# A change to a kernel

A Trainium2 kernel in raw Bass. Each change is traced through the code before it is run; then its result is given, and at the end why.

## The inputs

From the reference program:

~~~python
D_MODEL = 1024
BATCH = 1
SEQ = 512
DEPTH = 2
CHUNK = 64
N_META = 16
D_FF = 2816
N_BRANCH = 3
BRANCH_W = 512
RW_HEADS = 8
RW_HEAD = 64
RW_LORA_W = 64
RW_LORA_A = 64
RW_LORA_G = 128
RW_COLS = 3 * BRANCH_W + RW_LORA_W + RW_LORA_A + RW_LORA_G
RW_GN_EPS = 64e-5
ML_HEADS = 4
ML_HEAD = 128
ML_CONV = 4
ML_CHUNK = 64
ML_COLS = 4 * BRANCH_W + 2 * ML_HEADS
DSA_HEADS = 8
DSA_HEAD = 64
DSA_LATENT = 128
IDX_HEADS = 8
IDX_HEAD = 64
TOPK_MAX = 256
QBLOCK = 128
DSA_COLS = BRANCH_W + DSA_LATENT + IDX_HEADS * IDX_HEAD + IDX_HEAD + IDX_HEADS
GATE_COLS = N_BRANCH * D_MODEL
N_IN = RW_COLS + ML_COLS + DSA_COLS + GATE_COLS
NORM_EPS = 1e-6
kernel_name = "hybrid_rwkv7_mlstm_dsa_macaron_encoder"
_drawn_inputs = setup_inputs
def setup_inputs(seed: int = 0) -> dict:
    key = jax.random.key(seed)
    ks = iter(jax.random.split(key, 32))
    f32 = jnp.float32
    def nrm(shape, scale):
        return jax.random.normal(next(ks), shape, f32) * scale
    return {
        "x": nrm((BATCH, SEQ, D_MODEL), 1.0),
        "meta_tokens": nrm((N_META, D_MODEL), 1.0),
        "norm_gain": 1.0 + nrm((DEPTH, 6, D_MODEL), 0.02),
        "ffn_w_in": nrm((DEPTH, 2, D_MODEL, 2 * D_FF), D_MODEL ** -0.5),
        "ffn_w_out": nrm((DEPTH, 2, D_FF, D_MODEL), D_FF ** -0.5),
        "w_in": nrm((DEPTH, D_MODEL, N_IN), D_MODEL ** -0.5),
        "rw_mu": jax.random.uniform(next(ks), (DEPTH, RW_COLS), f32),
        "rw_w0": jnp.linspace(-6.5, -1.5, BRANCH_W, dtype=f32) + nrm((DEPTH, BRANCH_W), 0.1),
        "rw_w_up": nrm((DEPTH, RW_LORA_W, BRANCH_W), RW_LORA_W ** -0.5),
        "rw_a0": nrm((DEPTH, BRANCH_W), 0.1),
        "rw_a_up": nrm((DEPTH, RW_LORA_A, BRANCH_W), RW_LORA_A ** -0.5),
        "rw_g_up": nrm((DEPTH, RW_LORA_G, BRANCH_W), RW_LORA_G ** -0.5),
        "rw_k_k": 0.85 + nrm((DEPTH, BRANCH_W), 0.02),
        "rw_k_a": 1.0 + nrm((DEPTH, BRANCH_W), 0.02),
        "rw_r_k": nrm((DEPTH, RW_HEADS, RW_HEAD), 0.1),
        "rw_gn_gain": 1.0 + nrm((DEPTH, BRANCH_W), 0.02),
        "rw_gn_bias": nrm((DEPTH, BRANCH_W), 0.02),
        "ml_conv_w": nrm((DEPTH, ML_CONV, 2 * BRANCH_W), ML_CONV ** -0.5),
        "ml_conv_b": nrm((DEPTH, 2 * BRANCH_W), 0.02),
        "ml_i_bias": nrm((DEPTH, ML_HEADS), 0.1),
        "ml_f_bias": jnp.linspace(3.0, 6.0, ML_HEADS, dtype=f32) + nrm((DEPTH, ML_HEADS), 0.1),
        "ml_norm_gain": 1.0 + nrm((DEPTH, BRANCH_W), 0.02),
        "dsa_kv_norm": 1.0 + nrm((DEPTH, DSA_LATENT), 0.02),
        "dsa_w_uk": nrm((DEPTH, DSA_HEADS, DSA_HEAD, DSA_LATENT), DSA_HEAD ** -0.5),
        "dsa_w_uv": nrm((DEPTH, DSA_HEADS, DSA_LATENT, DSA_HEAD), DSA_LATENT ** -0.5),
        "w_branch": nrm((DEPTH, N_BRANCH, BRANCH_W, D_MODEL), BRANCH_W ** -0.5),
        "w_out": nrm((DEPTH, D_MODEL, D_MODEL), D_MODEL ** -0.5),
    }
def setup_inputs(seed=0):
    import zlib
    import numpy as np
    out = dict(_drawn_inputs(seed))
    spreads = {}
    factors = {'rw_k_k': 3.073,
     'rw_gn_gain': 2.938,
     'ml_conv_b': 2.812,
     'ml_i_bias': 64.0,
     'ml_norm_gain': 2.836,
     'dsa_kv_norm': 3.766}
    for name, (base, spread) in spreads.items():
        noise = np.random.default_rng([zlib.crc32(name.encode()), seed]).standard_normal(out[name].shape)
        drawn = base * np.exp(spread * noise) if base else spread * noise
        out[name] = __import__('jax').numpy.asarray(drawn.astype(out[name].dtype))
    for name, factor in factors.items():
        out[name] = (out[name] * factor).astype(out[name].dtype)
    return out
~~~

## The kernel

This version passes the check below. Parts that the changes do not touch are left out, as marked.

~~~python
import math
from contextlib import ExitStack
import numpy as np
import concourse.bass as bass
from concourse import mybir
F32 = mybir.dt.float32
F32R = mybir.dt.float32r
ALU = mybir.AluOpType
ACT = mybir.ActivationFunctionType
AX = mybir.AxisListType.X
ds = bass.ds
P = 128
D_MODEL, SEQ, N_META, DEPTH, D_FF = 1024, 512, 16, 2, 2816
T = SEQ + N_META
H2 = T // 2
KD = D_MODEL // P
# ... lines 17 to 20 left out
C_DSA = RW_COLS + ML_COLS
C_KIDX = C_DSA + BW + P + 512
C_GATE = C_KIDX + 64 + 8
# ... lines 24 to 27 left out
GC = 3
# ... lines 29 to 31 left out
FILL, TAKEN, NEG = -3.0e38, -3.3e38, -1.0e30
DECAY = -math.exp(-0.5)
G_NORM, G_CONVW, G_CONVB, G_MU, G_W0, G_A0, G_KK, G_KA, G_RK, G_GG, G_GB, G_MLN, G_KVN = (
# ... lines 35 to 37 left out
T_MQ, T_MK, T_MV, T_MO = 14, 18, 22, 26
T_DQ, T_CKV, T_QI = 30, 34, 35
# ... lines 40 to 45 stand in the diff
    def __call__(self, ins):
        self.n += 1
# ... lines 48 to 56 left out
def build_program(nc, x, meta_tokens, norm_gain, ffn_w_in, ffn_w_out, w_in, rw_mu, rw_w0, rw_w_up,
# ... lines 58 to 61 left out
    with ctx:
# ... lines 63 to 67 left out
        def S(name):
            if name not in named:
                if len(named) == len(signals):
                    signals.append(sem(f"signal{len(signals)}"))
                named[name] = signals[len(named)]
            return named[name]
# ... lines 74 to 76 left out
        PS = ctx.enter_context(nc.psum_tensor("PS", [P, 8, 512], F32))
        h = sb(ctx, "h", [P, KD, T])
        fo = sb(ctx, "fo", [P, KD, T])
        uh = sb(ctx, "u_high", [P, KD, T], F32R)
        ul = sb(ctx, "u_low", [P, KD, T], F32R)
        ssq = nc.alloc_sbuf_tensor_at("ssq", [P, 3, T], F32, offset=nc.sbuf_base - 3 * T * 4)
# ... lines 83 to 90 left out
        rs = sb(ctx, "rs", [P, T])
# ... lines 92 to 94 left out
        act_evac, dve_evac = sem("act_evac"), sem("dve_evac")
# ... lines 96 to 99 left out
        def exact(dst, wh, wl, xh, xl, first, final):
            nc.tensor.matmul(dst, wh, xh, start=first, stop=False)
            nc.tensor.matmul(dst, wh, xl, start=False, stop=False)
            return nc.tensor.matmul(dst, wl, xh, start=False, stop=final)
# ... lines 104 to 128 left out
        def halves(ap):
            return ap.rearrange("p (a n) -> p a n", a=2)
        class Params:
            def __init__(self, st):
                self.pa = sb(st, "pa", [P, P])
                self.pb = sb(st, "pb", [P, P])
            def load(self, sp, l):
                pa, pb = self.pa, self.pb
                come = S("params_come")
                sp.dma_start(pa[0:48, :], norm_gain[ds(l, 1)].rearrange("a g (k p) -> (a g k) p", p=P)).then_inc(come, 16)
                sp.dma_start(pa[48:80, :], ml_conv_w[ds(l, 1)].rearrange("a g (k p) -> (a g k) p", p=P)
                             ).then_inc(come, 16)
                sp.dma_start(pa[80:88, :], ml_conv_b[ds(l, 1)].rearrange("a (k p) -> (a k) p", p=P)).then_inc(come, 16)
                at = 0
                for src in (rw_mu, rw_w0, rw_a0, rw_k_k, rw_k_a, None, rw_gn_gain, rw_gn_bias,
                            ml_norm_gain, dsa_kv_norm):
                    if src is None:
                        sp.dma_start(pb[at:at + 4, :], rw_r_k[ds(l, 1)].rearrange(
                            "a (k b) p -> (a k) (b p)", b=2)).then_inc(come, 16)
                        at += 4
                        continue
                    n = src.shape[-1] // P
                    sp.dma_start(pb[at:at + n, :], src[ds(l, 1)].rearrange("a (k p) -> (a k) p", p=P)
                                 ).then_inc(come, 16)
                    at += n
                assert at == G_END - G_MU
            def turn(self, pe, bank):
                pe.wait_ge(S("params_come"), 13 * 16)
                nc.tensor.transpose(bank[:, 0:G_MU], self.pa[0:G_MU, :], ident[0:G_MU, 0:G_MU])
                n = G_END - G_MU
                nc.tensor.transpose(bank[:, G_MU:G_END], self.pb[0:n, :], ident[0:n, 0:n]
                                    ).then_inc(S("params_turned"), 1)
            def out(self, v, bank):
                v.wait_ge(S("params_turned"), 1)
                nc.vector.tensor_copy(prm[:], bank[:, 0:G_END]).then_inc(S("params"), 1)
# ... lines 164 to 230 left out
        class Lead:
            def __init__(self, st, ring, pre, banks, later):
                self.ring, self.pre, self.later = ring, pre, later
                self.rq = sb(st, "rq", [P, 2, 8])
                self.idle = PS[:, banks[2], 0:P]
                self.sums = PS[:, banks[0]]
                self.wide_sums = PS[:, banks[0]:banks[0] + 2, 0:H2]
                self.spread = PS[:, banks[1]:banks[1] + 2].rearrange("p a n -> p (a n)")[:, 0:T]
# ... lines 239 to 284 left out
            def tensor_post(self, pe):
                self.column_sums(ssq[:, 2], True, False)
                self.column_sums(ssq[:, 1], False, True).then_inc(S("summed"), 1)
# ... lines 288 to 290 left out
            def tensor_square(self, pe, k):
                pe.wait_ge(S("squares"), k + 1)
                if not self.later:
                    self.column_sums(self.ring[k % 2], k == 0, k == KD - 1).then_inc(S("h_summed"), 1)
# ... lines 295 to 308 left out
            def vector(self, v):
# ... lines 310 to 320 left out
                for k in range(KD):
                    own(nc.vector.tensor_tensor(fo[:, k], fo[:, k], self.spread, ALU.mult))
                    nc.vector.tensor_tensor(h[:, k], h[:, k], fo[:, k], ALU.add).then_inc(S("h_new"), 1)
# ... lines 324 to 330 left out
                if self.later:
                    own(nc.vector.tensor_scalar(halves(rs[:]), self.wide_sums, 1.0 / D_MODEL, EPS, ALU.mult, ALU.add))
                    v.sem_inc(S("sums_read"), 1)
                    nc.vector.reciprocal(rs[:], rs[:]).then_inc(S("recip"), 1)
# ... lines 335 to 337 left out
                def subtract(k):
# ... lines 339 to 350 left out
        def phase_post_norm(st):
            lead = Lead(st, None, None, (4, 6, 0), False)
            with nc.Block() as block:
# ... lines 354 to 359 left out
                @block.vector
# ... lines 361 to 390 stand in the diff
                sg = sb(st, "sg", [P, 2, T])
                hid = sb(st, "hid", [P, 2, T])
                wi = ffn_w_in[ds(l, 1), which].rearrange("a (k p) n -> p (a k) n", p=P)
                wo = ffn_w_out[ds(l, 1), which].rearrange("a (k p) n -> p (a k) n", p=P)
                NI = KF // 2
                NIN = 2 * 2 * KF
# ... lines 397 to 405 stand in the diff
                        def load(n, r, src):
                            sp.wait_ge(S("split"), n + 1)
                            sp.sem_inc(S("asked"), 1)
                            sp.dma_start(W[:, r, 0:src.shape[1]], src).then_inc(landed[r], 16)
                        sp.sem_inc(S("split"), R)
# ... lines 411 to 417 stand in the diff
                                for q in range(2):
                                    load(8 * i + 2 * s + q, (2 * s + q) % R, wi[:, 4 * q:4 * q + 4, ds(c, P)])
                        for u in range(NOUT):
                            (k0, nk), c = PARTS[u % len(PARTS)], u // len(PARTS) * P
                            load(NIN + u, u % R, wo[:, k0:k0 + nk, c:c + P])
                    @block.gpsimd
                    def _(g):
                        def low(n, r, nk):
                            g.wait_ge(S("high"), n + 1)
                            g.sem_inc(S("pool_passed"), 1)
                            g.tensor_tensor(WL[:, r, 0:nk], W[:, r, 0:nk], WH[:, r, 0:nk].bitcast(F32), ALU.subtract
                                            ).then_inc(S("split"), 1)
                        with g.Fori(0, NI) as i:
# ... lines 431 to 433 left out
                            low(NIN + u, u % R, PARTS[u % len(PARTS)][1])
# ... lines 435 to 443 stand in the diff
                        def tile(i, s):
# ... lines 445 to 449 left out
                        pe.sem_inc(S("unit_done"), R)
# ... lines 451 to 466 left out
                        for u in range(NOUT):
                            m, (k0, nk) = u // len(PARTS), PARTS[u % len(PARTS)]
                            pe.wait_ge(S("split"), NIN + u + 1 + R)
                            if k0 == 0:
# ... lines 471 to 473 left out
                                    pe.wait_ge(S("out_put"), m - 3)
# ... lines 475 to 483 stand in the diff
                            pe.wait_ge(S("out_put"), KD - 3)
                            nextp.turn(pe, PS[:, 0])
# ... lines 486 to 489 left out
                    def _(act):
                        def high(n, turn, r, nk):
                            act.wait_ge(landed[r], 16 * turn + 16)
                            act.wait_ge(S("unit_done"), n + 1)
                            act.sem_inc(S("act_passed"), 1)
# ... lines 495 to 501 stand in the diff
                        lead.scalar(act, first_high)
                        high(7, 1, 3, 4)
                        silu(0, 0)
                        with act.Fori(1, NI) as i:
# ... lines 506 to 512 left out
                        for u in range(NOUT):
# ... lines 514 to 517 left out
                            if u >= 9 and u % 6 == 3:
                                out.put(act, u // 6 - 1, R + NIN + u - 3)
                        out.put(act, KD - 1, R + NIN + NOUT)
                    @block.vector
                    def _(v):
                        lead.vector(v)
                        v.wait_ge(S("rs"), 1)
# ... lines 525 to 548 stand in the diff
                        out.add(v)
                        if nextp:
                            v.wait_ge(S("gs"), 1)
                            nextp.out(v, PS[:, 0])
            clear()
# ... lines 554 to 560 stand in the diff
            yl = sb(st, "y_low", [P, 4, T], F32R)
            part = sb(st, "part", [P, 2, T])
            gt = sb(st, "gt", [P, 4, T])
            wv = w_in[ds(l, 1)].rearrange("a (k p) n -> p (a k) n", p=P)
            wo = w_out[ds(l, 1)].rearrange("a (k p) n -> p (a k) n", p=P)
            wb = w_branch[ds(l, 1)].rearrange("a g (k p) n -> p (a g k) n", p=P)
            units = [("b", 0, m, 0) for m in range(KD)]
            for s in (1, 2):
                for m in range(KD):
                    units += [("g", s, m, 0), ("g", s, m, 4), ("b", s, m, 0)]
# ... lines 571 to 581 stand in the diff
                    for u, (kind, s, m, k0) in enumerate(units):
# ... lines 583 to 597 left out
                def _(act):
                    def high(u):
                        act.wait_ge(landed[u % R], 16 * (u // R))
                        act.wait_ge(done, u - R + 1)
                        nc.scalar.activation(WH[:, u % R], W[:, u % R], ACT.Copy).then_inc(S("high"), 1)
                    def y_high(s):
# ... lines 604 to 621 stand in the diff
                        if kind == "g" and k0:
                            gate((s - 1) * KD + m)
                        if kind == "b" and m == KD - 1 and s < 2:
                            y_high(s + 1)
                        if kind == "o" and k0:
                            out.put(act, m, u - R + 1)
                @block.tensor
                def _(pe):
                    for u, (kind, s, m, k0) in enumerate(units):
# ... lines 631 to 633 left out
                        if kind == "g":
                            if k0 == 0 and n >= 2:
                                pe.wait_ge(act_evac, n - 1)
                            dst, x, high_, low_, nk = gate_ps(n), k0, uh, ul, KD
                        elif kind == "b":
                            if q >= 2:
                                pe.wait_ge(S("multiplied"), q - 1)
                            dst, x, high_, low_, nk = branch_ps(q), 0, yh, yl, 4
                        else:
                            if k0 == 0:
                                if m < 2:
                                    pe.wait_ge(act_evac, NG - 1 + m)
                                elif m < 4:
# ... lines 647 to 660 stand in the diff
                    pe.wait_ge(S("out_put"), KD - 3)
# ... lines 662 to 664 left out
                def _(v):
                    own = Chain(v, dve_own)
                    tt = nc.vector.tensor_tensor
# ... lines 668 to 694 stand in the diff
            with nc.Block() as block:
# ... lines 696 to 719 left out
        def phase_rwkv(pj, pj_dsa, tok, y_of, l, st):
# ... lines 721 to 750 left out
            ORDER = (T_WA,) + tuple(range(T_K, T_K + 4)) + (T_G,) + tuple(range(T_R, T_R + 4)) + tuple(
                range(T_V, T_V + 4))
            nrw = len(ORDER)
            def put(act, i, ps):
                if i < nrw:
                    t = ORDER[i]
                    if i >= RAW:
                        act.wait_ge(S("mixed"), i - RAW + 1)
                    nc.scalar.activation(halves(raw[:, i % RAW]), ps, ACT.Copy)
                    return nc.scalar.activation(halves(pj[:, t]), ps, ACT.Copy, scale=omm[:, t:t + 1])
                t = i - nrw
                n = P if t < 9 else 80
                return nc.scalar.activation(halves(pj_dsa[0:n, t]), ps[0:n], ACT.Copy)
            columns = [((0, P * t, P),) for t in ORDER] + [((0, C_DSA + P * t, P),) for t in range(9)] + [
# ... lines 765 to 948 left out
                    pe.wait_ge(S("d_out"), dense.tiles)
# ... lines 950 to 957 left out
            sg = sb(rec, "sg", [P, 2, GC, 5, 64])
# ... lines 959 to 1170 left out
            with nc.Block() as block:
                y = yb
                pair = lambda q: PS[:, 2 * q:2 * q + 2, 0:H2]
                B_PAIR, S_PAIR, G_PAIR = (1, 2, 1, 2), (3, 1, 3, 1), (0, 2, 0, 2)
                @block.vector
                def _(v):
# ... lines 1177 to 1195 left out
                    def gated(m):
                        v.wait_ge(S("joined"), m + 1)
                        v.wait_ge(S("gates"), m + 1)
                        stt(out=halves(y[:, m]), in0=halves(y[:, m]), scalar=col(G_GB, m), in1=pair(G_PAIR[m]),
                            op0=ALU.add, op1=ALU.mult).then_inc(S("gated"), 1)
                    bonus_terms(0)
                    for m in range(4):
                        v.wait_ge(S("sum_y"), m + 1)
                        stt(out=halves(y[:, m]), in0=pair(m), scalar=-1.0 / 64, in1=halves(y[:, m]),
                            op0=ALU.mult, op1=ALU.add).then_inc(S("centred"), 1)
# ... lines 1206 to 1223 left out
                def _(act):
                    for m in range(4):
                        act.wait_ge(S("centred"), m + 1)
                        nc.scalar.activation(s3[:, m], y[:, m], ACT.Square).then_inc(S("y_squares"), 1)
# ... lines 1228 to 1230 left out
                def _(pe):
# ... lines 1232 to 1254 left out
                    def gates(m):
# ... lines 1256 to 1272 left out
                    gates(1)
                    for m in (2, 3):
                        pe.wait_ge(S("scaled"), m - 1)
                        spread_out(m)
                        pe.wait_ge(S("gated"), m - 1)
# ... lines 1278 to 1284 stand in the diff
                else:
# ... lines 1286 to 1292 stand in the diff
                self.freed = [max([x + 1 for x in range(t) if self.bank[x] == self.bank[t]], default=0)
                              for t in range(self.tiles)]
                self.per = KD // self.UK
                self.units = self.tiles * self.per
                self.given, self.split, self.emptied, self.lowered = 0, 0, 0, 0
                self.order = [(t, k0) for t in range(self.tiles) for k0 in range(0, KD, self.UK)]
                if pair:
                    self.order[0:2 * self.per] = [(t, k0) for k0 in range(0, KD, self.UK) for t in range(2)]
                self.arrivals = []
                count = [0] * self.RING
                for u in range(self.units):
                    count[u % self.RING] += 16 * len(columns[self.order[u][0]])
                    self.arrivals.append(count[u % self.RING])
                for u in range(self.units, self.units + len(ahead)):
                    count[u % self.RING] += 16
                    self.arrivals.append(count[u % self.RING])
                self.all_units = self.units + len(ahead)
            def load(self, sp, u):
                r = u % self.RING
                if u >= self.RING:
                    sp.wait_ge(S("d_split"), u - self.RING + 1)
                if u >= self.units:
                    sp.dma_start(self.W[:, r], self.ahead[u - self.units]).then_inc(landed[r], 16)
                    return
                t, k0 = self.order[u]
                for at, c, n in self.columns[t]:
                    sp.dma_start(self.W[:, r, :, at:at + n], self.wv[:, k0:k0 + self.UK, c:c + n]
                                 ).then_inc(landed[r], 16)
            def high(self, act, u):
# ... lines 1322 to 1325 left out
                nc.scalar.activation(self.WH[:, r], self.W[:, r], ACT.Copy).then_inc(S("d_high"), 1)
# ... lines 1327 to 1335 left out
            def product(self, u, j):
                r, (t, k0) = u % self.RING, self.order[u]
# ... lines 1338 to 1346 stand in the diff
            def leading_pair(self, pe, ready):
# ... lines 1348 to 1355 left out
            def blocks(self, pe, n):
                for i in range(self.given, self.given + n):
                    u = i // self.UK
                    t, k0 = self.order[u]
                    if i % self.UK == 0:
                        pe.wait_ge(S("d_split"), u + 1)
                        if k0 == 0 and self.freed[t]:
                            pe.wait_ge(S("d_out"), self.freed[t])
                    self.product(u, i % self.UK)
                self.given += n
            def after(self, act, given, whole=True, upto=None):
                while whole and KD * (self.emptied + 1) <= given:
# ... lines 1368 to 1374 stand in the diff
                    self.split += 1
        def phase_dsa(pj, tok, pj_ml, y_of, l, st):
# ... lines 1377 to 1394 left out
            put = lambda act, t, ps: nc.scalar.activation(halves(pj_ml[:, t]), ps, ACT.Copy)
# ... lines 1396 to 1407 left out
            def ahead(j, hd):
                return ("logits", j, hd) if hd < H else ("index", j + 1, hd - H) if j + 2 < NQ else (
                    "logits", j + 1, hd - H) if j + 1 < NQ else None
            with nc.Block() as block:
                @block.sync
                def _(sp):
# ... lines 1414 to 1417 left out
                    sp.dma_start(wuv[:], dsa_w_uv[ds(l, 1)].rearrange("o h c d -> c (o h) d")).then_inc(loaded, 16)
# ... lines 1419 to 1421 left out
                def _(pe):
# ... lines 1423 to 1444 left out
                    def turn(j, hd):
# ... lines 1446 to 1451 left out
                            pe.wait_ge(S("d_out"), dense.tiles)
                        for m in range(j + 1):
                            k0, kn = QT[m]
                            dst = meta(j)[:, 0:n] if m == 0 else PS[0:kn, 4, (m - 1) * P:(m - 1) * P + n]
                            last = nc.tensor.transpose(dst, lg[0:n, e % 3, k0:k0 + kn], ident[0:n, 0:n])
                        last.then_inc(S("probs_turned"), 1)
                    def values(j, a):
# ... lines 1459 to 1463 left out
                        for m in range(j + 1):
                            k0, kn = QT[m]
# ... lines 1466 to 1517 left out
                def _(act):
# ... lines 1519 to 1559 left out
                    for hd in range(H):
                        act.wait_ge(S("qlat_made"), hd + 1)
                        m = hd % 2 + 1
                        nc.scalar.activation(halves(qlat[:, hd]), PS[:, 2 * m:2 * m + 2, 0:H2], ACT.Copy,
                                             scale=0.125).then_inc(S("qlat"), 1)
# ... lines 1565 to 1597 left out
                def _(v):
                    own = Chain(v, dve_own)
                    assert TOPK == 16 * H
                    def scores(j):
                        n, nk = QT[j][1], sum(QT[j])
# ... lines 1603 to 1614 left out
                    def select(j):
                        n, nk = QT[j][1], sum(QT[j])
# ... lines 1617 to 1620 left out
                    nc.vector.reciprocal(rs[:], rs[:]).then_inc(S("ckv_recip"), 1)
# ... lines 1622 to 1632 left out
                    for j, (t0, n) in enumerate(QT):
                        nk = t0 + n
# ... lines 1635 to 1637 left out
                        def maxima(hd):
# ... lines 1639 to 1643 left out
                            own(nc.vector.tensor_tensor_reduce(
                                out=lg[0:n, q, 0:nk], in0=flat(2 * (hd % 2))[0:n, 0:nk], in1=bias[0:n, j % 2, 0:nk],
                                scale=1.0, scalar=TAKEN, op0=ALU.add, op1=ALU.max, accum_out=stat[0:n, q, 0:1]))
# ... lines 1647 to 1668 left out
                        if more:
                            nk1 = sum(QT[j + 1])
                            b1 = bias[:, (j + 1) % 2]
# ... lines 1672 to 1678 stand in the diff
            cv = sb(st, "cv", [P, 8, T])
# ... lines 1680 to 1692 left out
            hq = cv[:, MQ:MQ + 4]
# ... lines 1694 to 1702 stand in the diff
            given = [sum(START) + sum(PER_STEP[0:e + 1]) for e in range(len(steps))]
# ... lines 1704 to 1709 left out
            pair = lambda b: PS[:, b:b + 2, 0:H2]
# ... lines 1711 to 1715 left out
            with nc.Block() as block:
                @block.sync
                def _(sp):
                    for c, src in enumerate((ml_i_bias, ml_f_bias)):
                        sp.dma_start(ibf[:, c:c + 1], src[ds(l, 1)].rearrange("a h -> h a")).then_inc(loaded, 16)
# ... lines 1721 to 1723 left out
                def _(pe):
# ... lines 1725 to 1735 left out
                    def values(e):
# ... lines 1737 to 1739 left out
                        if i == 0 and hd == 1:
                            pe.wait_ge(S("d_out"), dense.tiles)
# ... lines 1742 to 1973 left out
                def _(act):
                    own = Chain(act, act_own)
                    def v_out(j):
                        n = ST_[j][1]
                        act.wait_ge(S("v_turned"), j + 1)
                        nc.scalar.activation(vt[0:n, j], PS[0:n, 4 + j % 2, :], ACT.Copy).then_inc(S("v_out"), 1)
                    def silu(m):
                        act.wait_ge(S("convolved"), m + 1)
                        at_ = (MQ, MK)[m % 2] + m // 2
                        nc.scalar.activation(cv[:, at_], cv[:, at_], ACT.Silu).then_inc(S("silu"), 1)
# ... lines 1984 to 1995 left out
                    nc.scalar.activation(pj[:, MO:MO + 4], pj[:, MO:MO + 4], ACT.Sigmoid).then_inc(S("o_gate"), 1)
# ... lines 1997 to 2001 left out
                    for hd in range(H):
                        act.wait_ge(S("spread"), hd + 1)
                        nc.scalar.activation(halves(nmb[:, hd]), pair(SPREAD[hd]), ACT.Copy).then_inc(S("spread_out"), 1)
# ... lines 2005 to 2010 left out
                    def sums_out(hd):
                        act.wait_ge(S("summed"), NS * (hd + 1))
                        nc.scalar.activation(hy[:, hd], shifted(out_bank(hd)), ACT.Copy).then_inc(S("sums_out"), 1)
                        act.wait_ge(S("sums_out"), hd + 1)
                        nc.scalar.activation(hq[:, hd], hy[:, hd], ACT.Square).then_inc(S("h_squares"), 1)
# ... lines 2016 to 2019 left out
                    for e, (hd, i) in enumerate(steps):
# ... lines 2021 to 2024 left out
                        if i == 1:
# ... lines 2026 to 2028 left out
                            nc.scalar.activation(weights[:], ss[:, (e - 1) % 2], ACT.Copy).then_inc(S("weights"), 1)
# ... lines 2030 to 2034 left out
                    dense.after(act, KD * dense.tiles)
# ... lines 2036 to 2038 left out
        def run(phase, *args):
            with ExitStack() as st:
# ... lines 2041 to 2053 stand in the diff
                tok = sb(outer, "tok", [P, 5, 16], side="right")
                with ExitStack() as late:
                    with ExitStack() as front:
                        pj_dsa = sb(front, "pj_dsa", [P, 10, T])
                        with ExitStack() as st:
                            pj = sb(st, "pj_rw", [P, 14, T])
                            phase_rwkv(pj, pj_dsa, tok, y_of, l, st)
                            clear()
                        pj_ml = sb(late, "pj_ml", [P, 16, T], side="right")
                        with ExitStack() as st:
                            phase_dsa(pj_dsa, tok, pj_ml, y_of, l, st)
                        clear()
                    ring = tuple(sb(outer, n, [P, 4, 4, P], dt)
# ... lines 2067 to 2073 stand in the diff
                    debug(nc, "y_dsa", y_dsa, l)
# ... lines 2075 to 2083 stand in the diff
        "rw_a_up", "rw_g_up", "rw_k_k", "rw_k_a", "rw_r_k", "rw_gn_gain", "rw_gn_bias", "ml_conv_w", "ml_conv_b",
        "ml_i_bias", "ml_f_bias", "ml_norm_gain", "dsa_kv_norm", "dsa_w_uk", "dsa_w_uv", "w_branch", "w_out"]
# ... lines 2086 to 2098 left out
~~~

## The check

Each version is built for the chip and then run in the instruction-level simulator with its race detector on. The run must end, and the outputs must be finite and agree with the reference within bounds. A version can fail by a data race, a semaphore race, a deadlock, NaN or inf, wrong values, a read of memory that it has not written, or a refusal by the build. The simulator fills memory that was never written with NaN and refuses most reads of bytes that still belong to an earlier tile. The race detector takes semaphore waits and drains, with what follows from them, as order. Queue order serves between TensorE's matmuls and transposes, except in the row-tile case below; on another engine it does not order a compute instruction's write after an earlier compute instruction's read, whatever the distance. It also counts as data races, when nothing orders them, two engines on one PSUM bank and 32-partition quadrant, reads included; two matmuls from different row tiles of one tiling mode into one bank and quadrant; and two Pool instructions in which different Q7 cores both read or both write the same 16 partitions, the cores being counted from each operand's start partition. A wait on an engine's compute instruction covers its earlier compute instructions. Most reads of SBUF or PSUM bytes last written under another tensor's name are refused, padding included.

## Change 1, to the kernel above

~~~diff
--- before.py
+++ after.py
@@ -40,6 +40,15 @@
 NPROJ = 39
 QT = [(0, N_META)] + [(N_META + P * j, P) for j in range(SEQ // P)]
 ST_ = [(s, min(P, T - s)) for s in range(0, T, P)]
+class Cut:
+    def __init__(self, t0):
+        self.t0 = t0
+        self.a, self.n = (2, H2) if t0 == 0 else (1, T - t0)
+    def span(self, a):
+        return slice(self.t0 + a * self.n, self.t0 + (a + 1) * self.n)
+    def of(self, ap):
+        return ap[:, self.t0:T].rearrange("p (a n) -> p a n", a=self.a)
+WHOLE, TOKENS = Cut(0), Cut(N_META)
 class Chain:
     def __init__(self, eng, s):
         self.eng, self.s, self.n, self.base = eng, s, 0, 0
@@ -361,30 +370,34 @@
                 def _(v):
                     lead.vector(v)
         class Out:
-            def __init__(self, st, gain, scale, done):
+            def __init__(self, st, gain, scale, done, cut):
                 self.gs = sb(st, "gs", [P, KD])
-                self.gain, self.scale, self.done = gain, scale, done
+                self.gain, self.scale, self.done, self.cut = gain, scale, done, cut
             def gains(self, v):
                 nc.vector.tensor_scalar(self.gs[:], prm[:, self.gain:self.gain + KD], self.scale, None, ALU.mult
                                         ).then_inc(S("gs"), 1)
             def put(self, act, m, ready):
-                ps = PS[:, 2 * (m % 4):2 * (m % 4) + 2, 0:H2]
+                cut = self.cut
+                ps = PS[:, 2 * (m % 4):2 * (m % 4) + cut.a, 0:cut.n]
                 act.wait_ge(self.done, ready)
                 if m == 0:
                     act.wait_ge(S("gs"), 1)
                 if m >= 2:
                     act.wait_ge(S("added"), max(1, m - 2))
-                nc.scalar.activation(halves(ssq[:, m % 2]), ps, ACT.Square).then_inc(S("out_squares"), 1)
-                nc.scalar.activation(halves(fo[:, m]), ps, ACT.Copy, scale=self.gs[:, m:m + 1]
+                nc.scalar.activation(cut.of(ssq[:, m % 2]), ps, ACT.Square).then_inc(S("out_squares"), 1)
+                nc.scalar.activation(cut.of(fo[:, m]), ps, ACT.Copy, scale=self.gs[:, m:m + 1]
                                      ).then_inc(S("out_put"), 1)
             def add(self, v):
                 for m in range(1, KD - 1):
                     v.wait_ge(S("out_squares"), m + 1)
+                    if m == 1 and self.cut.t0:
+                        nc.vector.memset(ssq[:, 1:3, 0:self.cut.t0], 0.0)
                     if m > 1:
                         v.wait_ge(S("added"), m - 1)
-                    nc.vector.tensor_tensor(ssq[:, 2], ssq[:, 2] if m > 1 else ssq[:, 0], ssq[:, m % 2], ALU.add
-                                            ).then_inc(S("added"), 1)
-        def phase_ffn(hh, hl, l, which, pre, gain):
+                    t = slice(self.cut.t0, T)
+                    nc.vector.tensor_tensor(ssq[:, 2, t], ssq[:, 2, t] if m > 1 else ssq[:, 0, t], ssq[:, m % 2, t],
+                                            ALU.add).then_inc(S("added"), 1)
+        def phase_ffn(hh, hl, l, which, pre, gain, cut):
             with ExitStack() as st:
                 R = 4
                 W, WH, WL = (sb(st, n, [P, R, 4, P], dt) for n, dt in (("W", F32), ("W_high", F32R), ("W_low", F32R)))
@@ -397,9 +410,9 @@
                 PARTS = tuple((k0, min(4, KF - k0)) for k0 in range(0, KF, 4))
                 NOUT = len(PARTS) * KD
                 first = [(t, k0) for k0 in (0, 4) for t in range(2)] + [(t, k0) for t in (2, 3) for k0 in (0, 4)]
-                out = Out(st, gain, 0.5, S("unit_done"))
+                out = Out(st, gain, 0.5, S("unit_done"), cut)
                 lead = Lead(st, [hid[:, 0], hid[:, 1]], pre, (4, 6, 0), True)
-                nextp = Params(st) if which else None
+                nextp = Params(st) if which and l + 1 < DEPTH else None
                 with nc.Block() as block:
                     @block.sync
                     def _(sp):
@@ -411,7 +424,7 @@
                         for n, (t, k0) in enumerate(first):
                             load(n, n % R, wi[:, k0:k0 + 4, t // 2 * P + t % 2 * D_FF:t // 2 * P + t % 2 * D_FF + P])
                         if nextp:
-                            nextp.load(sp, sp.snap(1 - l))
+                            nextp.load(sp, l + 1)
                         with sp.Fori(1, NI) as i:
                             for s in range(4):
                                 c = sp.snap((2 * i + s // 2) * P + (s % 2) * D_FF)
@@ -435,9 +448,9 @@
                     @block.tensor
                     def _(pe):
                         def product(s, r, j, k):
-                            for a in range(2):
-                                half = slice(a * H2, (a + 1) * H2)
-                                last = exact(PS[:, 2 * s + a, 0:H2], WH[:, r, j], WL[:, r, j],
+                            for a in range(cut.a):
+                                half = cut.span(a)
+                                last = exact(PS[:, 2 * s + a, 0:cut.n], WH[:, r, j], WL[:, r, j],
                                              uh[:, k, half], ul[:, k, half], k == 0, k == KD - 1)
                             if j == 3:
                                 last.then_inc(S("unit_done"), 1)
@@ -475,9 +488,9 @@
                             for k in range(k0, k0 + nk):
                                 if m == 0 and (k % 4 == 0 or k == KF - 1):
                                     pe.wait_ge(S("hidden_low"), k + 1 if k >= KF - 2 else min(k + 4, KF - 2))
-                                for a in range(2):
-                                    half = slice(a * H2, (a + 1) * H2)
-                                    last = exact(PS[:, 2 * (m % 4) + a, 0:H2], WH[:, u % R, k - k0], WL[:, u % R, k - k0],
+                                for a in range(cut.a):
+                                    half = cut.span(a)
+                                    last = exact(PS[:, 2 * (m % 4) + a, 0:cut.n], WH[:, u % R, k - k0], WL[:, u % R, k - k0],
                                                  hh[:, k, half], hl[:, k, half], k == 0, k == KF - 1)
                             last.then_inc(S("unit_done"), 1)
                         if nextp:
@@ -495,7 +508,7 @@
                             nc.scalar.activation(WH[:, r, 0:nk], W[:, r, 0:nk], ACT.Copy).then_inc(S("high"), 1)
                         def silu(i, j):
                             act.wait_ge(S("gate_out"), 2 * i + j + 1)
-                            nc.scalar.activation(sg[:, j], sg[:, j], ACT.Silu).then_inc(act_evac, 1)
+                            nc.scalar.activation(sg[:, j, cut.t0:T], sg[:, j, cut.t0:T], ACT.Silu).then_inc(act_evac, 1)
                         def first_high(act, k):
                             for n in {None: (0, 1), 0: (2,), 1: (3,), 5: (4,), 6: (5,), 7: (6,)}.get(k, ()):
                                 high(n, n // R, n % R, 4)
@@ -525,24 +538,25 @@
                         v.wait_ge(S("unit_done"), 2 * R)
                         with v.Fori(0, NI) as i:
                             for j in range(2):
-                                ps = lambda s: PS[:, 4 * j + 2 * s:4 * j + 2 * s + 2, 0:H2]
+                                ps = lambda s: PS[:, 4 * j + 2 * s:4 * j + 2 * s + cut.a, 0:cut.n]
+                                of_hid, of_sg = hid[:, j, cut.t0:T], sg[:, j, cut.t0:T]
                                 v.wait_ge(S("unit_done"), 8 * i + 4 * j + 2 + R)
-                                nc.vector.tensor_tensor(halves(sg[:, j]), ps(0), halves(rs[:]), ALU.mult
+                                nc.vector.tensor_tensor(cut.of(sg[:, j]), ps(0), cut.of(rs[:]), ALU.mult
                                                         ).then_inc(S("gate_out"), 1)
                                 v.wait_ge(S("gate_out"), 2 * i + j + 1)
                                 v.sem_inc(dve_evac, 1)
                                 v.wait_ge(S("unit_done"), 8 * i + 4 * j + 4 + R)
-                                nc.vector.tensor_tensor(halves(hid[:, j]), ps(1), halves(rs[:]), ALU.mult
+                                nc.vector.tensor_tensor(cut.of(hid[:, j]), ps(1), cut.of(rs[:]), ALU.mult
                                                         ).then_inc(dve_evac, 1)
                                 v.wait_ge(dve_evac, 4 * i + 2 * j + 6)
                                 v.wait_ge(act_evac, 2 * i + j + 1)
-                                nc.vector.tensor_tensor(hid[:, j], hid[:, j], sg[:, j], ALU.mult
+                                nc.vector.tensor_tensor(of_hid, of_hid, of_sg, ALU.mult
                                                         ).then_inc(S("hidden"), 1)
                                 v.wait_ge(S("hidden"), 2 * i + j + 1)
-                                part = lambda t: t[:, ds(2 * i + j, 1), :].rearrange("p a n -> p (a n)")
-                                nc.vector.tensor_copy(part(hh), hid[:, j]).then_inc(S("hidden_high"), 1)
+                                part = lambda t: t[:, ds(2 * i + j, 1), cut.t0:T].rearrange("p a n -> p (a n)")
+                                nc.vector.tensor_copy(part(hh), of_hid).then_inc(S("hidden_high"), 1)
                                 v.wait_ge(S("hidden_high"), 2 * i + j + 1)
-                                nc.vector.tensor_tensor(part(hl), hid[:, j], part(hh).bitcast(F32), ALU.subtract
+                                nc.vector.tensor_tensor(part(hl), of_hid, part(hh).bitcast(F32), ALU.subtract
                                                         ).then_inc(S("hidden_low"), 1)
                                 v.wait_ge(S("hidden_low"), 2 * i + j + 1)
                         out.gains(v)
@@ -554,7 +568,7 @@
         def branch_blocks(l):
             wb = w_branch[ds(l, 1)].rearrange("a g (k p) n -> p (a g k) n", p=P)
             return [wb[:, 0:4, m * P:(m + 1) * P] for m in range(KD)]
-        def phase_merge(gates, y_of, mh, ml, ring, l, gain, st):
+        def phase_merge(gates, y_of, mh, ml, ring, l, gain, cut, st):
             R = 4
             W, WH, WL = ring
             yh = sb(st, "y_high", [P, 4, T], F32R)
@@ -571,11 +585,11 @@
             units += [("o", 0, m, k0) for m in range(KD) for k0 in (0, 4)]
             NU = len(units)
             at_unit = {u: i for i, u in enumerate(units)}
-            gate_ps = lambda n: PS[:, 2 * (n % 2):2 * (n % 2) + 2, 0:H2]
-            branch_ps = lambda q: PS[:, 4 + 2 * (q % 2):6 + 2 * (q % 2), 0:H2]
+            gate_ps = lambda n: PS[:, 2 * (n % 2):2 * (n % 2) + cut.a, 0:cut.n]
+            branch_ps = lambda q: PS[:, 4 + 2 * (q % 2):4 + 2 * (q % 2) + cut.a, 0:cut.n]
             NG = 2 * KD
             done = S("unit_done")
-            out = Out(st, gain, 1.0, done)
+            out = Out(st, gain, 1.0, done, cut)
             with nc.Block() as block:
                 @block.sync
                 def _(sp):
@@ -604,18 +618,18 @@
                         if s:
                             act.wait_ge(done, at_unit["b", s - 1, KD - 1, 0] + 1)
                         for k in range(4):
-                            nc.scalar.activation(yh[:, k], y_of[s][:, k], ACT.Copy).then_inc(S("y_high"), 1)
+                            nc.scalar.activation(yh[:, k, cut.t0:T], y_of[s][:, k, cut.t0:T], ACT.Copy).then_inc(S("y_high"), 1)
                     def gate(n):
                         act.wait_ge(done, at_unit["g", 1 + n // KD, n % KD, 4] + 1)
                         if n >= 4:
                             act.wait_ge(S("multiplied"), KD + n - 3)
-                        nc.scalar.activation(halves(gt[:, n % 4]), gate_ps(n), ACT.Sigmoid).then_inc(act_evac, 1)
+                        nc.scalar.activation(cut.of(gt[:, n % 4]), gate_ps(n), ACT.Sigmoid).then_inc(act_evac, 1)
                     y_high(0)
                     for u in range(NU + R):
                         if R <= u < NU:
                             high(u)
                         if u < KD:
-                            nc.scalar.activation(gates[:, u], gates[:, u], ACT.Sigmoid).then_inc(S("first_gate"), 1)
+                            nc.scalar.activation(gates[:, u, cut.t0:T], gates[:, u, cut.t0:T], ACT.Sigmoid).then_inc(S("first_gate"), 1)
                         if u < R:
                             continue
                         kind, s, m, k0 = units[u - R]
@@ -647,14 +661,14 @@
                                     pe.wait_ge(S("multiplied"), 3 * KD - 3 + m)
                                 else:
                                     pe.wait_ge(S("out_put"), m - 3)
-                            dst, x, high_, low_, nk = PS[:, 2 * (m % 4):2 * (m % 4) + 2, 0:H2], k0, mh, ml, KD
+                            dst, x, high_, low_, nk = PS[:, 2 * (m % 4):2 * (m % 4) + cut.a, 0:cut.n], k0, mh, ml, KD
                         for j in range(4):
                             if kind == "b" and m == 0:
                                 pe.wait_ge(S("y_low"), 4 * s + j + 1)
                             if kind == "o" and m == 0:
                                 pe.wait_ge(S("mixture"), k0 + j + 1)
-                            for a in range(2):
-                                half = slice(a * H2, (a + 1) * H2)
+                            for a in range(cut.a):
+                                half = cut.span(a)
                                 last = exact(dst[:, a], WH[:, u % R, j], WL[:, u % R, j], high_[:, x + j, half],
                                              low_[:, x + j, half], x + j == 0, x + j == nk - 1)
                         last.then_inc(done, 1)
@@ -668,27 +682,27 @@
                     def y_low(s):
                         for k in range(4):
                             v.wait_ge(S("y_high"), 4 * s + k + 1)
-                            tt(yl[:, k], y_of[s][:, k], yh[:, k].bitcast(F32), ALU.subtract).then_inc(S("y_low"), 1)
+                            tt(yl[:, k, cut.t0:T], y_of[s][:, k, cut.t0:T], yh[:, k, cut.t0:T].bitcast(F32), ALU.subtract).then_inc(S("y_low"), 1)
                     y_low(0)
                     out.gains(v)
                     for m in range(KD):
                         v.wait_ge(done, at_unit["b", 0, m, 0] + 1)
                         v.wait_ge(S("first_gate"), m + 1)
-                        tt(halves(gates[:, m]), branch_ps(m), halves(gates[:, m]), ALU.mult).then_inc(S("multiplied"), 1)
+                        tt(cut.of(gates[:, m]), branch_ps(m), cut.of(gates[:, m]), ALU.mult).then_inc(S("multiplied"), 1)
                     for s in (1, 2):
                         y_low(s)
                         for m in range(KD):
                             n, q = (s - 1) * KD + m, s * KD + m
-                            x = gates[:, m]
+                            x = gates[:, m, cut.t0:T]
                             v.wait_ge(done, at_unit["b", s, m, 0] + 1)
                             v.wait_ge(act_evac, n + 1)
-                            tt(halves(part[:, q % 2]), branch_ps(q), halves(gt[:, n % 4]), ALU.mult
+                            tt(cut.of(part[:, q % 2]), branch_ps(q), cut.of(gt[:, n % 4]), ALU.mult
                                ).then_inc(S("multiplied"), 1)
                             v.wait_ge(S("multiplied"), q + 1)
-                            own(tt(x, x, part[:, q % 2], ALU.add))
+                            own(tt(x, x, part[:, q % 2, cut.t0:T], ALU.add))
                             if s == 2:
-                                own(nc.vector.tensor_copy(mh[:, m], x))
-                                tt(ml[:, m], x, mh[:, m].bitcast(F32), ALU.subtract).then_inc(S("mixture"), 1)
+                                own(nc.vector.tensor_copy(mh[:, m, cut.t0:T], x))
+                                tt(ml[:, m, cut.t0:T], x, mh[:, m, cut.t0:T].bitcast(F32), ALU.subtract).then_inc(S("mixture"), 1)
                     out.add(v)
         def phase_end(st):
             ot = sb(st, "ot", [P, 4, D_MODEL])
@@ -1278,7 +1292,7 @@
                         gates(m)
         class Dense:
             UK, RING = 4, 3
-            def __init__(self, st, wv, columns, put, banks, pair=False, ring=None, ahead=()):
+            def __init__(self, st, wv, columns, put, banks, pair=False, ring=None, ahead=(), cut=WHOLE):
                 if ring:
                     self.W, self.WH, self.WL = ring
                     self.RING = self.W.shape[1]
@@ -1286,7 +1300,7 @@
                     self.W = sb(st, "dW", [P, self.RING, self.UK, P])
                     self.WH = sb(st, "dW_high", [P, self.RING, self.UK, P], F32R)
                     self.WL = sb(st, "dW_low", [P, self.RING, self.UK, P], F32R)
-                self.ahead = ahead
+                self.ahead, self.cut = ahead, cut
                 self.wv, self.columns, self.put = wv, columns, put
                 self.tiles = len(columns)
                 self.bank = [banks[t % len(banks)] for t in range(self.tiles)]
@@ -1338,9 +1352,9 @@
                 k = k0 + j
                 bank = self.bank[t]
                 m = sum(n for _, _, n in self.columns[t])
-                for a in range(2):
-                    half = slice(a * H2, (a + 1) * H2)
-                    last = exact(PS[0:m, bank + a, 0:H2], self.WH[:, r, j, 0:m], self.WL[:, r, j, 0:m],
+                for a in range(self.cut.a):
+                    half = self.cut.span(a)
+                    last = exact(PS[0:m, bank + a, 0:self.cut.n], self.WH[:, r, j, 0:m], self.WL[:, r, j, 0:m],
                                  uh[:, k, half], ul[:, k, half], k == 0, k == KD - 1)
                 if j == self.UK - 1:
                     last.then_inc(S("d_unit"), 1)
@@ -1368,7 +1382,7 @@
                     t = self.emptied
                     act.wait_ge(S("d_unit"), self.per * (t + 1))
                     bank = self.bank[t]
-                    self.put(act, t, PS[:, bank:bank + 2, 0:H2]).then_inc(S("d_out"), 1)
+                    self.put(act, t, PS[:, bank:bank + self.cut.a, 0:self.cut.n]).then_inc(S("d_out"), 1)
                     self.emptied += 1
                 while self.split < min(upto or self.all_units, given // self.UK + self.RING):
                     self.high(act, self.split)
@@ -1672,7 +1686,7 @@
                             own(nc.vector.tensor_scalar(b1[:, 0:nk1], score[:, 0:nk1], TAKEN, NEG,
                                                         ALU.not_equal, ALU.mult))
                             own(nc.vector.memset(b1[0:64, nk1 - 64:nk1], NEG))
-        def phase_mlstm(pj, tok, gates, y_of, ring, l, st):
+        def phase_mlstm(pj, tok, gates, y_of, ring, l, cut, st):
             H = 4
             MQ, MK, MV, MO = 0, 4, 8, 12
             NS = len(ST_)
@@ -1694,9 +1708,9 @@
             rq = sb(st, "ml_rq", [P, 4 * len(ST_)])
             flat = lambda b: PS[:, b:b + 2].rearrange("p a n -> p (a n)")
             hy = y_of[1]
-            put = lambda act, t, ps: nc.scalar.activation(halves(gates[:, t]), ps, ACT.Copy)
+            put = lambda act, t, ps: nc.scalar.activation(cut.of(gates[:, t]), ps, ACT.Copy)
             dense = Dense(st, w_in[ds(l, 1)].rearrange("a (k p) n -> p (a k) n", p=P),
-                          [((0, C_GATE + P * t, P),) for t in range(KD)], put, (6, 2, 6, 2, 6, 2, 6, 6), ring=ring, ahead=branch_blocks(l)[0:4])
+                          [((0, C_GATE + P * t, P),) for t in range(KD)], put, (6, 2, 6, 2, 6, 2, 6, 6), ring=ring, ahead=branch_blocks(l)[0:4], cut=cut)
             steps = [(hd, i) for hd in range(H) for i in range(NS)]
             START = (16, 6, 34)
             PER_STEP = (2, 2, 2, 1, 1) + (0,) * (len(steps) - NS)
@@ -2041,13 +2055,14 @@
                 phase(st, *args)
             clear()
         run(phase_start)
-        with nc.Fori(0, DEPTH) as l:
-            def ffn(which, gain):
+        for l in range(DEPTH):
+            after = WHOLE if l + 1 < DEPTH else TOKENS
+            def ffn(which, gain, cut):
                 with ExitStack() as st:
                     hh = sb(st, "hidden_high", [P, KF, T], F32R)
                     hl = sb(st, "hidden_low", [P, KF, T], F32R)
-                    phase_ffn(hh, hl, l, which, G_NORM + KD * 4 * which, gain)
-            ffn(0, G_NORM + KD)
+                    phase_ffn(hh, hl, l, which, G_NORM + KD * 4 * which, gain, cut)
+            ffn(0, G_NORM + KD, WHOLE)
             with ExitStack() as outer:
                 y_dsa = sb(outer, "y_dsa", [P, 4, T])
                 y_of = (fo[:, 0:4], fo[:, 4:8], y_dsa[:])
@@ -2067,7 +2082,7 @@
                                  for n, dt in (("W", F32), ("W_high", F32R), ("W_low", F32R)))
                     gates = sb(outer, "gates", [P, KD, T])
                     with ExitStack() as st:
-                        phase_mlstm(pj_ml, tok, gates, y_of, ring, l, st)
+                        phase_mlstm(pj_ml, tok, gates, y_of, ring, l, after, st)
                     clear()
                 if debug is not None:
                     debug(nc, "fo", fo, l)
@@ -2075,9 +2090,9 @@
                 mh = sb(outer, "mixed_high", [P, KD, T], F32R)
                 ml = sb(outer, "mixed_low", [P, KD, T], F32R)
                 with ExitStack() as st:
-                    phase_merge(gates, y_of, mh, ml, ring, l, G_NORM + 3 * KD, st)
+                    phase_merge(gates, y_of, mh, ml, ring, l, G_NORM + 3 * KD, after, st)
                 clear()
-            ffn(1, G_NORM + 5 * KD)
+            ffn(1, G_NORM + 5 * KD, after)
         run(phase_post_norm)
         run(phase_end)
 _INS = ["x", "meta_tokens", "norm_gain", "ffn_w_in", "ffn_w_out", "w_in", "rw_mu", "rw_w0", "rw_w_up", "rw_a0",
~~~

### Trace

1. Hunks, in order.
 - `Cut`: WHOLE is t0=0, a=2, n=264. TOKENS is t0=16, a=1, n=512.
 - `Out`: PSUM source, `ssq` and `fo` are cut; a memset of `ssq[:, 1:3, 0:16]` is new.
 - `phase_ffn`: `Params` only when another layer follows, loaded with `l + 1`; products, `sg`, `hid`, `hh`, `hl` are cut.
 - `phase_merge`: `gate_ps`, `branch_ps`, `yh`, `yl`, `gates`, `gt`, `part`, `mh`, `ml` are cut.
 - `Dense`: `cut=WHOLE` by default. `phase_mlstm`: `put` and `Dense` take the cut.
 - Driver: a Python loop over `DEPTH` replaces `nc.Fori`; `after` is WHOLE for l=0 and TOKENS for l=1.

2. `Cut` arithmetic. WHOLE.span(0)=0:264 and span(1)=264:528, the old halves; `of` gives [P,2,264] as `halves` did. TOKENS.span(0)=16:528, and `of` gives [P,1,512]. One product covers 512 fp32 columns, 2048 bytes, exactly one PSUM bank. The Trainium skill's PSUM page caps a matmul output at one bank and 512 fp32, so the size is legal. With a=1 the first matmul's flag clears only its own bank, and the three terms of `exact` go there.

3. PSUM indices under TOKENS.
 - FFN: `product` writes bank 2s; the reader `PS[:, 4*j+2*s : 4*j+2*s+1, 0:512]` with j=0, s=0,1 reads banks 0 and 2; with j=1, banks 4 and 6. Tile s=2j+s matches.
 - Out: m=0..7 writes bank 2*(m%4), and `put` reads the same bank.
 - Merge: gates n=0,1 use banks 0,2; branches use 4,6 (old upper end 6+2(q%2) equals 4+2(q%2)+2 for a=2). `dst[:, a]` with a=0 indexes a [P,1,512] view.
 - Dense: banks 6 and 2.
 Each is a subset of the earlier footprint and no wait on a bank was removed, so no engine pair gains a shared bank.

4. Does `Out.add` read unwritten or stale columns? The next `tensor_post` sums `ssq[:, 2]` and `ssq[:, 1]` over all 528 columns. Under TOKENS, `put` writes `ssq[:, m%2, 16:528]`. At m=1 vector waits for out_squares >= 2, zeroes slots 1 and 2 in columns 0:16, then adds slots 0 and 1 into slot 2 over 16:528. m=2..6 continue on 16:528; m=7 leaves its square in slot 1. So both slots are complete under the name `ssq`; slot 0's meta columns are never read by those sums.

5. Is the memset ordered? ACT writes columns 16:528 of slot 1 for m=1,3,5,7, disjoint bytes from 0:16. Vector's own adds are disjoint too. In `phase_ffn` the lead's PE reads of `ssq[:, 2]` and `ssq[:, 1]` come earlier in the same block; vector has since waited on `unit_done` of later matmuls, and `S("summed")` hangs on the last sum. The out matmuls come after those PE reads in TensorE order, and `out_squares` follows them. The memset lacks an increment, but the following add on vector carries `added`, whose wait covers it. The race question is closed by those two chains.

6. Meta columns of `fo`. `put` skips `fo[:, m, 0:16]`, and the next lead does `fo[:, k] * self.spread` and adds into `h` over all columns. The bytes there hold `y_of[0]`, `y_of[1]` or older `fo` values, under the name `fo`; layer 0 with WHOLE wrote every column. The sum is zero, so the normaliser is about 1/sqrt(EPS), near 1000 with NORM_EPS 1e-6. After the merge: about 1e3 times y; after the last FFN, another factor of 1e3. Squares of such numbers stay far below 3e38, hence finite.

7. Do those meaningless meta values reach a token? After the last mixer, remaining work is the merge, FFN and norms, all per column: the matmuls contract over partitions, and the column sums stay per column. Attention, recurrence and convolution in layer 1 read projections made at full width, after the WHOLE `ffn(0)`, by `Dense` with its default cut. `phase_end`'s lines are left out, but the program's result is the 512 tokens by the shape of `SEQ`. Nothing printed mixes columns afterwards.

8. FFN operands under TOKENS. `sg` is written by `cut.of`, Silu reads `sg[:, j, 16:528]`, and the multiply uses `of_hid`, `of_sg`. `part(hh)`/`part(hl)` write 16:528; PE reads `hh[:, k, half]` with half 16:528. `hid` as the lead's ring is used whole, earlier. No read exceeds its write.

9. Is `part`'s rearrangement legal? `t[:, ds(2*i+j, 1), 16:528]` has a unit dim of step 528 before 512 elements, merged as `(a n)`. The steps do not chain (512 against 528). The passing `wi = ffn_w_in[ds(l, 1), which].rearrange("a (k p) n -> p (a k) n")` merges a unit dim whose step is twice the span of k, because `which` selects one of two. So a non-chaining unit dim is already merged by this builder.

10. Merge operands. For s=0..2, `yh` and `yl` are written at 16:528 and read at `half`. `gates` is written by mlstm's `cut.of(gates[:, t])` with the same `after`, then Sigmoid, multiply and add on 16:528. `gt[:, n%4]` and `part[:, q%2]` match. `mh`, `ml` written at 16:528, read at half. Counts of increments (`multiplied` 24, `mixture` 8, `y_high` 12) are unchanged, so no wait value moves.

11. Parameters. For l=0, which=1, `nextp.load(sp, 1)` issues 13 loads and the wait is 13*16, as before; `prm` is replaced at the end. For l=1 no `Params`: the load, turn and out are all under `if nextp`, so waits and increments vanish together. `phase_post_norm` has `pre` None and scales with `fo`, whose gain was already applied by `gs`.

12. Python loop. Could a second build of each phase collide in tensor names or signals? `ffn` already builds `hidden_high`, `W`, `sg` twice in the old body, and `named` is reused after `clear()`, whose body is left out. Every phase ends in `clear()`. `ds(l, 1)` with an integer is an ordinary slice, and `sp.snap` is no longer applied to `1 - l`. Scopes close before the next layer, so space does not grow. The argument orders of `phase_mlstm`, `phase_merge` and `phase_ffn` match their calls; `Cut` uses T, H2 and N_META, defined above it.

13. Weighing. The riskiest new access is the lead's full-width sum over `ssq` slots 1 and 2 after a cut write; `nc.vector.memset(ssq[:, 1:3, 0:self.cut.t0], 0.0)` closes it. Next is the unit-dim merge, supported by the `wi` view. No fault is found in the printed lines; the forecast is that the version passes, with residual doubt in left-out code that handles `l`.

Verdict before the run: it passes the check (chance of passing: 86 in 100).

### Result

The version passed the check. It also gave the right result on a Trainium2 chip.

## Why change 1 passed

A near version read memory that it had not written, or went out of bounds:

~~~text
RuntimeError: Attempt to read data for sbuf tensor ssq_49 (id: 10) accessed memory that's potentially conflicting with
  - u_low_1 (line 85, 
~~~

From that version to this one:

~~~diff
--- before.py
+++ after.py
@@ -391,8 +391,11 @@
                 for m in range(1, KD - 1):
                     v.wait_ge(S("out_squares"), m + 1)
+                    if m == 1 and self.cut.t0:
+                        nc.vector.memset(ssq[:, 1:3, 0:self.cut.t0], 0.0)
                     if m > 1:
                         v.wait_ge(S("added"), m - 1)
-                    nc.vector.tensor_tensor(ssq[:, 2], ssq[:, 2] if m > 1 else ssq[:, 0], ssq[:, m % 2], ALU.add
-                                            ).then_inc(S("added"), 1)
+                    t = slice(self.cut.t0, T)
+                    nc.vector.tensor_tensor(ssq[:, 2, t], ssq[:, 2, t] if m > 1 else ssq[:, 0, t], ssq[:, m % 2, t],
+                                            ALU.add).then_inc(S("added"), 1)
         def phase_ffn(hh, hl, l, which, pre, gain, cut):
             with ExitStack() as st:
~~~

The change holds because every full-width read of `ssq` after a cut write finds bytes last written under `ssq`. `ssq` is no separate memory: `offset=nc.sbuf_base - 3 * T * 4`, directly after `ul`, lays its 6336 bytes over the end of `u_low`, three 2112-byte rows. Under TOKENS, `put` writes only `cut.of(ssq[:, m % 2])`, columns 16:528, so columns 0:16 still belong to `u_low`.

The near version added whole rows: `ssq[:, 2] if m > 1 else ssq[:, 0]` with `ssq[:, m % 2]`. Its message, a read of `ssq_49` "potentially conflicting with" `u_low_1`, names no instruction in the part printed; the first such add, m=1 under TOKENS, is the likely reader. The check's stated rule decides it: most reads of bytes last written under another tensor's name are refused, this one among them.

Two edits close it. The slice `t` keeps the adds off columns 0:16, so slot 0's leftover is never read there. `nc.vector.memset(ssq[:, 1:3, 0:self.cut.t0], 0.0)` gives slots 1 and 2 those columns under `ssq` before `tensor_post` sums them whole.

The memset follows `v.wait_ge(S("out_squares"), m + 1)`, which ACT raises after output matmuls that come later in TensorE order than the matmuls reading `ul`, so it overwrites no operand still in use. The next add's `added` increment covers it.

The trace in hindsight. The forecast was right. Step 4 decided it: it ran the adds for m=1 to 6 and found slots 1 and 2 complete "under the name `ssq`", with slot 0's first 16 columns unread. Recounted, this holds.

No step's conclusion is false, but step 3's "subset of the earlier footprint" holds for banks only: under TOKENS a product also covers columns 264:512 of its bank, which the old 0:264 halves left alone. Step 5 is incomplete: it orders the memset against reads of `ssq` but not against matmuls reading `ul`, whose bytes `ssq` overlays; the same `out_squares` chain covers these.

Step 7 rested on the left-out `phase_end`, step 12 on the left-out body of `clear()`, and step 9 argued the unit-dim merge by analogy. The passing run settles these for this kernel in the check; the chip run separately gave the right result.

To carry over. When a change narrows the columns written to a buffer laid over another tensor's bytes, list every later read still at full width, and check that each remaining column is written under the buffer's own name first and after the other tensor's last use.
